# Transformer stack with forget-gated, differential and latent attention and gated feed-forwards

A Trainium2 kernel in Tile, and a series of changes to it. Each change is traced through the code, then its result is given.

The kernel keeps activations transposed, 128 features by 512 tokens per slab tile, and builds a Python list of items that `run` emits in turn. Each weight or attention product is done as three float32r matmuls on hi and lo parts, accumulated in one PSUM bank of an eight-slot pool. Weight chunks are loaded by DMA into `ws`, split into `wh` and `wl` by ScalarE and VectorE, and read by TensorE. Deferred work sits in `Chain` objects that `flush` advances item by item or that `finish` and `get` run on demand. Semaphores and slot waits come from Tile's record of which instruction writes and reads each tile.

## The inputs

The reference program's inputs, by name, type and shape:

~~~text
x: float32 [1, 512, 1024]
norm1_g: float32 [1, 1024]
w_in: float32 [1, 1024, 2056]
b_forget: float32 [1, 8]
w_pool: float32 [1, 4, 128, 128]
pool_scale: float32 [1, 512]
w_out: float32 [1, 1024, 1024]
norm2_g: float32 [1, 1024]
w_gate: float32 [1, 1024, 2816]
w_up: float32 [1, 1024, 2816]
w_down: float32 [1, 2816, 1024]
final_g: float32 [1024]
attn_norm_g_2: float32 [2, 1024]
ffn_norm_g_2: float32 [2, 1024]
da_w_qkv_2: float32 [1, 1024, 3072]
da_lam_q1_2: float32 [1, 64]
da_lam_k1_2: float32 [1, 64]
da_lam_q2_2: float32 [1, 64]
da_lam_k2_2: float32 [1, 64]
da_subln_g_2: float32 [1, 128]
da_w_o_2: float32 [1, 1024, 1024]
mla_w_in_2: float32 [1, 1024, 672]
mla_q_norm_g_2: float32 [1, 384]
mla_kv_norm_g_2: float32 [1, 256]
mla_w_uq_2: float32 [1, 384, 1536]
mla_w_ukv_2: float32 [1, 256, 2048]
mla_w_o_2: float32 [1, 1024, 1024]
ffn_w_up_2: float32 [2, 1024, 5632]
ffn_conv_w_2: float32 [2, 3, 5632]
ffn_conv_b_2: float32 [2, 5632]
ffn_w_down_2: float32 [2, 2816, 1024]
final_norm_g_2: float32 [1024]
~~~

## The kernel

This version passes the check below. Parts that the changes do not touch are left out, as marked.

~~~python
from contextlib import ExitStack
import concourse.bass as bass
import concourse.tile as tile
from concourse import mybir
from concourse._compat import with_exitstack
F32 = mybir.dt.float32
F32R = mybir.dt.float32r
I32 = mybir.dt.int32
AF = mybir.ActivationFunctionType
ALU = mybir.AluOpType
AX = mybir.AxisListType
PSUM = bass.MemoryType.PSUM
DRAM = bass.MemoryType.DRAM
T = 512
DM = 1024
KD = DM // 128
FF = 2816
NF = FF // 128
PARTS = ((0, 8), (8, 16), (16, 22))
NSLAB = 74
NEG = -1e30
EPS = 1e-6
LAMBDA_INIT = 0.8 - 0.6 * 1.0
STOP = None
GCOLS = {}
# ... lines 26 to 35 left out
NG = _gcols()
class Chunk:
    def __init__(self, ap):
        self.ap, self.w = ap, ap.shape[1]
        self.hi = self.lo = self.st = None
class Item:
    def __init__(self, fn, chunks=(), cost=0.0):
        self.fn, self.chunks, self.cost = fn, list(chunks), cost
class Chain:
    def __init__(self, kern, stages):
        self.k, self.st = kern, list(stages)
        self._book()
    def _book(self):
        if self.st:
            self.k.queue.append((self.k.tick + self.st[0][0], self))
    def step(self):
        if self.st:
            self.st.pop(0)[1]()
            self._book()
    def finish(self):
        while self.st:
            self.st.pop(0)[1]()
class Pair:
    def __init__(self):
        self.hi = self.lo = self.chain = None
    def get(self):
        if self.chain is not None:
            self.chain.finish()
        return self.hi, self.lo
class Acc:
    def __init__(self, kern, total, M=128):
        self.k, self.total, self.M, self.done, self.ps = kern, total, M, 0, None
    def add(self, wh, wl, h):
        if self.ps is None:
            self.ps = self.k.pj()
        first = self.done == 0
        self.done += 1
        self.k.mm3(self.ps[0:self.M, :], wh, wl, *h.get(), first, self.done == self.total)
class Kern:
    def __init__(self, ctx, tc, D, out):
        self.tc, self.nc, self.D, self.out = tc, tc.nc, D, out
        pool = lambda name, bufs, **k: ctx.enter_context(tc.tile_pool(name=name, bufs=bufs, **k))
        self.cp = pool("const", 1)
        self.slab = pool("slab", NSLAB)
        self.wsp = pool("ws", 3)
        self.whp = pool("wh", 4)
        self.wlp = pool("wl", 4)
        self.smp = pool("sm", 24)
        self.psp = pool("ps", 8, space=PSUM)
        self.dp = pool("dram", 1, space=DRAM)
        self.n = 0
        self.tick, self.queue = 0, []
    def S(self, dt=F32):
        self.n += 1
        return self.slab.tile([128, T], dt, tag="s", name=f"s{self.n}")
    def R(self):
        return self.S(F32R)
    def pj(self):
        self.n += 1
        return self.psp.tile([128, T], F32, tag="ps", name=f"ps{self.n}")
    def sm(self, w=4, dt=F32):
        self.n += 1
        return self.smp.tile([128, w], dt, tag=f"sm{w}", name=f"sm{self.n}")
    def g(self, name, k=0, n=1, p=128):
        o, _ = GCOLS[name]
        return self.gc[0:p, o + k:o + k + n]
    def mm3(self, out, wh, wl, ah, al, first, last):
        mm = self.nc.tensor.matmul
        mm(out, wh, ah, start=first, stop=False)
        mm(out, wh, al, start=False, stop=False)
        mm(out, wl, ah, start=False, stop=last)
    def lo(self, out, x, hi):
        self.nc.vector.tensor_tensor(out, x, hi.bitcast(F32), ALU.subtract)
    def split(self, x, scale=None, d=1, p=None, pre=()):
        p = Pair() if p is None else p
        def hi():
            p.hi = self.R()
            kw = {} if scale is None else {"scale": scale}
            self.nc.scalar.activation(p.hi, x, AF.Copy, **kw)
        def lo():
            p.lo = self.R()
            if scale is None:
                self.lo(p.lo, x, p.hi)
            else:
                self.nc.vector.scalar_tensor_tensor(p.lo, x, scale, p.hi.bitcast(F32), ALU.mult, ALU.subtract)
        if pre:
            p.chain = Chain(self, [*pre, (0, hi), (d, lo)])
        else:
            hi()
            p.chain = Chain(self, [(d, lo)])
        return p
    def flush(self):
        self.tick += 1
        while True:
            due = [e for e in self.queue if e[0] <= self.tick]
            if not due:
                return
            self.queue = [e for e in self.queue if e[0] > self.tick]
            for _, c in due:
                c.step()
    def rsqrt(self, src, n, w):
        V = self.nc.vector
        v, y, t = self.sm(w), self.sm(w), self.sm(w)
        V.tensor_scalar(v, src, 1.0 / n, EPS, ALU.mult, ALU.add)
        V.tensor_scalar(y.bitcast(I32), v.bitcast(I32), 1, None, ALU.logical_shift_right)
        V.tensor_scalar(y.bitcast(I32), y.bitcast(I32), -1, 0x5F3759DF, ALU.mult, ALU.add)
        for _ in range(3):
            V.scalar_tensor_tensor(t, y, -0.5, y, ALU.mult, ALU.mult)
            V.tensor_tensor(t, t, v, ALU.mult)
            V.scalar_tensor_tensor(y, t, 1.5, y, ALU.add, ALU.mult)
        return y
    def sums(self, acc):
        ps = self.pj()
        for j in range(4):
            self.nc.tensor.matmul(ps[:, j:j + 1], acc[:, j * 128:(j + 1) * 128], self.ones, start=True, stop=True)
        return ps[:, 0:4]
    def spread(self, col):
        ps = self.pj()
        for j in range(4):
            self.nc.tensor.matmul(
                ps[:, j * 128:(j + 1) * 128], col[:, j:j + 1].to_broadcast([128, 128]), self.ident,
                start=True, stop=True,
            )
        return ps
    def square_sum(self, acc, x, first, scale=None):
        nc = self.nc
        kw = {} if scale is None else {"scale": scale}
        if first:
            nc.scalar.activation(acc, x, AF.Square, **kw)
        else:
            sq = self.S()
            nc.scalar.activation(sq, x, AF.Square, **kw)
            nc.gpsimd.tensor_tensor(acc, acc, sq, ALU.add)
    def w_dma(self, c):
        self.n += 1
        c.st = self.wsp.tile([128, 1024], F32, tag="ws", name=f"ws{self.n}")
        self.nc.sync.dma_start(c.st[:, :c.w], c.ap)
    def w_hi(self, c):
        self.n += 1
        c.hi = self.whp.tile([128, 1024], F32R, tag="wh", name=f"wh{self.n}")
        self.nc.scalar.activation(c.hi[:, :c.w], c.st[:, :c.w], AF.Copy)
    def w_lo(self, c):
        self.n += 1
        c.lo = self.wlp.tile([128, 1024], F32R, tag="wl", name=f"wl{self.n}")
        self.nc.vector.tensor_tensor(c.lo[:, :c.w], c.st[:, :c.w], c.hi[:, :c.w].bitcast(F32), ALU.subtract)
    def run(self, items, NS=2):
        order, where, last = [], {}, {}
        for n, it in enumerate(items):
            for c in it.chunks:
                if id(c) not in where:
                    where[id(c)] = len(order)
                    order.append(c)
                last[id(c)] = n
        nd = nh = nl = 0
        cur = 0
        def his(n):
            nonlocal nd, nh
            while nh < len(order) and nh <= cur + NS and (nh < 4 or last[id(order[nh - 4])] < n):
                while nd <= nh:
                    self.w_dma(order[nd])
                    nd += 1
                self.w_hi(order[nh])
                nh += 1
        def los():
            nonlocal nd, nl
            while nl < nh:
                self.w_lo(order[nl])
                nl += 1
            while nd < len(order) and nd < nl + 3:
                self.w_dma(order[nd])
                nd += 1
        for n, it in enumerate(items):
            cur = max([where[id(c)] for c in it.chunks] + [cur])
            his(n)
            if nl <= cur:
                los()
            it.fn()
            self.flush()
            los()
            self.flush()
        while self.queue:
            self.flush()
    def wchunks(self, name):
        ap = self.D[name]
        return [Chunk(ap[i * 128:(i + 1) * 128, :]) for i in range(ap.shape[0] // 128)]
    def tile_items(self, specs, hs, defer=0, extra=(), grain=8):
        out = []
        extra = dict(extra)
        accs = []
        def part(a, s, lo, hi):
            ch, off, ks, M, done = s
            def fn():
                for q in range(lo, hi):
                    c0 = off + q * M
                    a.add(ch.hi[:, c0:c0 + M], ch.lo[:, c0:c0 + M], hs[ks[q]])
                if hi == len(ks):
                    done(a.ps)
            return Item(fn, [ch], (hi - lo) * 0.65)
        count = [0]
        def put(it):
            out.append(it)
            count[0] += 1
            out.extend(extra.pop(count[0], []))
        for s in specs:
            accs.append(Acc(self, len(s[2]), s[3]))
        for a, s in list(zip(accs, specs))[:defer]:
            put(part(a, s, 0, len(s[2]) - 1))
        for a, s in list(zip(accs, specs))[:defer]:
            put(part(a, s, len(s[2]) - 1, len(s[2])))
        for a, s in list(zip(accs, specs))[defer:]:
            for q in range(0, len(s[2]), grain):
                put(part(a, s, q, min(q + grain, len(s[2]))))
        for k in sorted(extra):
            out.extend(extra[k])
        return out
# ... lines 251 to 253 left out
            def fn():
                for t in range(t0, t0 + by):
                    if ci == 0:
                        ps[t] = self.pj()
                    for q in range(2):
                        hh, hl = hs[ks[2 * ci + q]].get()
                        ts = slice(t * 128, (t + 1) * 128)
                        wh, wl = c.hi[:, q * 512:(q + 1) * 512], c.lo[:, q * 512:(q + 1) * 512]
                        first = ci == 0 and q == 0
                        last = ci == len(chunks) - 1 and q == 1
                        mm = self.nc.tensor.matmul
                        mm(ps[t], hh[:, ts], wh, start=first, stop=False)
                        mm(ps[t], hh[:, ts], wl, start=False, stop=False)
                        mm(ps[t], hl[:, ts], wh, start=False, stop=last)
                    if ci == len(chunks) - 1:
                        done(t, ps[t])
# ... lines 270 to 273 left out
        def sq():
            if k == 0:
                st["acc"] = self.S()
            self.square_sum(st["acc"], x, k == 0)
            if g_sq is not None:
                if k == 0:
                    st["acc2"] = self.S()
                self.square_sum(st["acc2"], x, k == 0, scale=g_sq)
        st.setdefault("sq", []).append(Chain(self, [(2, sq)]))
    def norm_items(self, st, n=DM):
        def a():
            for c in st.get("sq", ()):
                c.finish()
            st["col"] = self.rsqrt(self.sums(st["acc"]), n, 4)
        def b():
            ps = self.spread(st["col"])
            st["b"] = self.S()
            self.nc.scalar.activation(st["b"], ps, AF.Copy)
        return [Item(a, cost=0.9)], [Item(b, cost=0.9)]
    def attn_steps(self, units, lag=2):
        nc, V = self.nc, self.nc.vector
        N = len(units)
        def logits(u, i):
            w = (i + 1) * 128
            lgs = []
            for qk in u["qk"]:
                lg = self.pj()
                qk(lg, i, w)
                lgs.append(lg)
            return lgs
        def expo(u, i, lgs):
            w = (i + 1) * 128
            P = []
            for lg in lgs:
                mx, nb, rs = self.sm(1), self.sm(1), self.sm(1)
                V.reduce_max(mx, lg[:, :w], AX.X)
                sc = u["scale"](i)
                if isinstance(sc, float):
                    V.tensor_scalar(nb, mx, -sc, None, ALU.mult)
                else:
                    V.scalar_tensor_tensor(nb, mx, -1.0, sc, ALU.mult, ALU.mult)
                p = self.S()
                nc.scalar.activation(p[:, :w], lg[:, :w], AF.Exp, bias=nb, scale=sc, accum_out=rs)
                P.append((p, rs))
            u.setdefault("E", {})[i] = P
        def weights(u, i):
            w = (i + 1) * 128
            P = u["E"].pop(i)
# ... lines 322 to 334 left out
        def trans(u, j):
# ... lines 336 to 341 left out
            def lo():
                pl = self.R()
                self.lo(pl[:, :w], tp[:, :w], ph[:, :w])
                u.setdefault("PT", {})[j] = (ph, pl)
            return lo
        def pv(u, j):
            if j == 0:
                u["pv"] = self.pj()
            ph, pl = u["PT"].pop(j)
            vh, vl = u["v"](j)
            w = (4 - j) * 128
            out = u["pv"][0:u["M"], j * 128:]
            mm = nc.tensor.matmul
            mm(out, vh, ph[:, :w], start=(j == 0), stop=False)
            mm(out, vh, pl[:, :w], start=False, stop=False)
            mm(out, vl, ph[:, :w], start=False, stop=(j == 3))
        LT = 4 + lag
        LP = LT + 2
        n_post = len(units[0].get("post", ()))
        steps = []
        for s in range(4 * N + LP + n_post):
            def at(x):
                return (units[x // 4], x % 4) if 0 <= x < 4 * N else None
            def fn(s=s):
                t, p, w, l = at(s - LT), at(s - LP), at(s - lag), at(s)
                lo = trans(*t) if t else None
                if w:
                    weights(*w)
                if p:
                    pv(*p)
                lgs = logits(*l) if l else None
                if l:
                    expo(*l, lgs)
                if lo:
                    lo()
                if p and p[1] == 3:
                    p[0]["done"](p[0]["pv"])
                for q in range(n_post):
                    e = at(s - LP - 1 - q)
                    if e and e[1] == 3:
                        e[0]["post"][q]()
            steps.append(Item(fn, cost=1.0))
        return steps
    def head_out(self, O, h, pv):
        n, r = h // 2, slice(64 * (h % 2), 64 * (h % 2) + 64)
        if h % 2 == 0:
            O[n] = Pair()
            O[n].hi, O[n].lo = self.R(), self.R()
        p = O[n]
        p.get()
        self.nc.scalar.activation(p.hi[r], pv[0:64], AF.Copy)
        p.chain = Chain(self, [(1, lambda: self.lo(p.lo[r], pv[0:64], p.hi[r]))])
    def weave(self, steps, fill):
        fs = [(a, b, it) for a, b, its in fill for it in its]
        tot, done, out = sum(f[2].cost for f in fs), 0.0, []
        for s, st in enumerate(steps):
            while fs and fs[0][1] is not None and fs[0][1] <= s:
                done += fs[0][2].cost
                out.append(fs.pop(0)[2])
            for q in range(len(fs) - 1, -1, -1):
                if fs[q][1] is not None and fs[q][1] <= s:
                    for f in fs[:q + 1]:
                        done += f[2].cost
# ... lines 405 to 413 left out
    def consts(self):
        nc, D = self.nc, self.D
        self.gc = self.cp.tile([128, NG], F32, name="gc")
        nc.scalar.dma_start(self.gc, D["gc"])
        self.cst = self.cp.tile([128, 128 + 128 + 64 + 8 + 8 + 128 + 64], F32, name="cst")
# ... lines 419 to 422 left out
        cr = self.cp.tile([128, 128 + 128 + 16 + 192], F32R, name="cr")
# ... lines 424 to 428 left out
        self.ones = self.cp.tile([128, 1], F32, name="ones")
        nc.vector.memset(self.ones, 1.0)
        self.lam4 = self.cp.tile([1, 256], F32, name="lam4")
        nc.scalar.dma_start(self.lam4, D["lam"])
        self.neglam = self.cp.tile([128, 1], F32, name="neglam")
        self.gg = self.cp.tile([128, 8], F32, name="gg")
        self.og = self.cp.tile([128, 1], F32, name="og")
    def tail_linear(self, wname, O, X, kgroup, defer, on_done):
        ch = self.wchunks(wname)
        def done(m):
            def f(ps):
                self.nc.vector.tensor_tensor(X[m], ps, X[m], ALU.add)
                if on_done:
                    on_done(m)
            return f
        return self.tile_items([(ch[m], 0, kgroup, 128, done(m)) for m in range(8)], O, defer=defer)
    def block1(self):
        nc, V = self.nc, self.nc.vector
        st = {"h": {}}
        items = []
        X = {}
        def load(k):
            X[k] = self.S()
            nc.sync.dma_start(X[k], self.D["xT"][k * 128:(k + 1) * 128, :])
        def first():
            for k in range(KD):
                load(k)
            self.consts()
            for k in range(KD):
                self.norm_in(st, k, X[k], self.g("norm1", k))
        items.append(Item(first))
        na, nb = self.norm_items(st)
        wq = self.wchunks("w_q")
        q, kk, v, cn, O, u = {}, {}, {}, {}, {}, {}
        def qk_done(dst, n):
            def f(ps):
                t = self.S()
                V.tensor_tensor(t, ps, st["b"], ALU.mult)
                dst[n] = self.split(t)
            return f
        def qk_spec(n):
            return [(wq[2 * n], 0, range(KD), 128, qk_done(q, n)), (wq[2 * n + 1], 0, range(KD), 128, qk_done(kk, n))]
        def f_done(ps):
            z, e, a = self.S(), self.S(), self.S()
            cn["a"] = a
            G = nc.gpsimd
            V.tensor_tensor(z[0:8], ps[0:8], st["b"][0:8], ALU.mult)
            V.tensor_scalar(z[0:8], z[0:8], self.g("bf", 0, 1, 8), None, ALU.add)
            V.scalar_tensor_tensor(e[0:8], z[0:8], -1.0, z[0:8], ALU.mult, ALU.min)
            nc.scalar.activation(e[0:8], e[0:8], AF.Exp)
            nc.scalar.activation(e[0:8], e[0:8], AF.Ln, bias=1.0)
            def scan():
                V.scalar_tensor_tensor(a[0:8], z[0:8], 0.0, e[0:8], ALU.min, ALU.subtract)
                d = 1
                while d < T:
                    x, b = cn["a"], self.S()
                    G.tensor_copy(b[0:8, 0:d], x[0:8, 0:d])
                    G.tensor_tensor(b[0:8, d:], x[0:8, d:], x[0:8, :T - d], ALU.add)
                    cn["a"], d = b, 2 * d
            def parts():
                x = cn["a"]
                c = cn["c"] = self.R()
                G.memset(c.bitcast(F32), 0.0)
                nc.scalar.activation(c[0:8], x[0:8], AF.Copy, scale=-8.0)
                nc.scalar.activation(c[64:72], x[0:8], AF.Copy, scale=-8.0)
                w = self.S()
                V.scalar_tensor_tensor(w[0:8], x[0:8], -8.0, c[0:8].bitcast(F32), ALU.mult, ALU.subtract)
                nc.scalar.activation(c[32:40], w[0:8], AF.Copy)
                nc.scalar.activation(c[96:104], w[0:8], AF.Copy)
            cn["ch"] = Chain(self, [(2, scan), (6, parts)])
        wf = self.wchunks("w_f")[0]
        items += self.tile_items(
            [*qk_spec(0), (wf, 0, range(KD), 8, f_done)], st["h"], defer=3, extra={2: na, 3: nb},
        )
        def v_done(t, ps):
            v[t] = self.split(ps, st["col"][:, t:t + 1])
        items += self.vnat_items(self.wchunks("w_v"), st["h"], range(KD), v_done)
        def unit(h):
            n, r = h // 2, slice(64 * (h % 2), 64 * (h % 2) + 64)
            def qk(lg, i, w):
                mm = nc.tensor.matmul
                ts = slice(i * 128, (i + 1) * 128)
                cn["ch"].finish()
                c = cn["c"]
                (qh, ql), (kh, kl) = q[n].get(), kk[n].get()
                mm(lg[:, :w], qh[r, ts], kh[r, :w], start=True, stop=False)
                mm(lg[:, :w], qh[r, ts], kl[r, :w], start=False, stop=False)
                mm(lg[:, :w], ql[r, ts], kh[r, :w], start=False, stop=False)
                mm(lg[:, :w], self.selP[r, h:h + 1].to_broadcast([64, 128]), c[r, :w], start=False, stop=False)
                mm(lg[:, :w], c[r, ts], self.selN[r, h:h + 1].to_broadcast([64, w]), start=False, stop=False)
                mm(lg[:, i * 128:w], self.identR, self.causR, start=False, stop=True)
            def done(pv):
                self.head_out(O, h, pv)
            return {"qk": [qk], "scale": lambda i: 0.125, "M": 64, "done": done,
                    "v": lambda j: [x[:, h * 64:(h + 1) * 64] for x in v[j].get()]}
        wu = self.wchunks("w_u")
        wp = self.wchunks("w_pool")[0]
        pooled = {}
        def u_done(gi):
            def f(ps):
                t = self.S()
                V.tensor_tensor(t, ps, st["b"], ALU.mult)
                a, d, W = t, 1, 2 << gi
                while d < W:
                    b = self.S()
                    nc.scalar.activation(b[:, 0:d], a[:, 0:d], AF.Copy)
                    nc.gpsimd.tensor_tensor(b[:, d:], a[:, d:], a[:, :T - d], ALU.add)
                    a, d = b, 2 * d
                o = self.S()
                V.scalar_tensor_tensor(o[:, 16:], a[:, 16:], 1.0 / W, t[:, 16:], ALU.mult, ALU.subtract)
                V.tensor_tensor(o[:, 0:16], a[:, 0:16], self.invc[:, gi * 16:gi * 16 + 16], ALU.mult)
                V.tensor_tensor(o[:, 0:16], o[:, 0:16], t[:, 0:16], ALU.subtract)
                pooled[gi] = self.split(o)
            return f
        u_items = self.tile_items([(wu[gi], 0, range(KD), 128, u_done(gi)) for gi in range(4)], st["h"], grain=4)
        def mix_done(gi):
            def f(ps):
                O[4 + gi] = self.split(ps, self.g("pscale", gi))
            return f
        mix_items = self.tile_items([(wp, gi * 128, [gi], 128, mix_done(gi)) for gi in range(4)], pooled)
        def reload():
            for k in range(KD):
                load(k)
# ... lines 552 to 561 left out
    def ffn(self, X, st, kind, layer, on_x):
# ... lines 563 to 575 left out
            def taps():
                V.scalar_tensor_tensor(c[:, 1:], t[:, :T - 1], cw(1), c[:, 1:], ALU.mult, ALU.add)
                V.scalar_tensor_tensor(c[:, 2:], t[:, :T - 2], cw(0), c[:, 2:], ALU.mult, ALU.add)
            return c, [(2, taps)]
        def scaled(ps):
            t = self.S()
            V.tensor_tensor(t, ps, st["b"], ALU.mult)
            return t, []
        def g_done(f):
            def fn(ps):
                t, stages = scaled(ps) if kind == "glu" else conv(ps, f)
                s = self.S()
                tmp[f] = s, Chain(self, [*stages, (0, lambda: nc.scalar.activation(s, t, AF.Silu))])
            return fn
        def u_done(f):
            def fn(ps):
                t, stages = scaled(ps) if kind == "glu" else conv(ps, 22 + f)
                s, ch = tmp.pop(f)
                a = self.S()
                def mul():
                    ch.finish()
                    V.tensor_tensor(a, s, t, ALU.mult)
                A[f] = self.split(a, pre=[*stages, (0, mul)], d=2)
            return fn
        for p, (f0, f1) in enumerate(PARTS):
# ... lines 601 to 608 left out
            last = p == len(PARTS) - 1
            def done(m, last=last):
                def f(ps):
                    V.tensor_tensor(X[m], ps, X[m], ALU.add)
                    if last:
                        on_x(m)
                return f
            items += self.tile_items([(wdn[m], 0, range(f0, f1), 128, done(m)) for m in range(8)], A, defer=2)
        return items
    def rope(self, ps, C, Sn, half, p=None, fac=None, post=()):
        nc, V = self.nc, self.nc.vector
        x, s, a = self.S(), self.S(), self.S()
        if fac is None:
            nc.scalar.activation(x, ps, AF.Copy)
        else:
            V.tensor_tensor(x, ps, fac(), ALU.mult)
        p = Pair() if p is None else p
        def mix():
            V.stream_shuffle(s, x, [(j + half) % (2 * half) if j < 2 * half else j for j in range(32)])
            nc.gpsimd.tensor_tensor(a, x, C(), ALU.mult)
            V.tensor_tensor(s, s, Sn(), ALU.mult)
        def add():
            V.tensor_tensor(a, a, s, ALU.add)
        return self.split(a, p=p, pre=[(1, mix), (1, add)])
    def chunk_mask(self, lg, i, w):
        self.nc.tensor.matmul(lg[:, w - 64:w], self.rowR, self.negR, start=False, stop=True)
    def diff(self, X, st):
        nc, V = self.nc, self.nc.vector
        items, q, kk, v, O, tb, sb = [], {}, {}, {}, {}, {}, {}
        xd = self.dp.tile([DM, T], F32, name="xd0")
        def na():
# ... lines 640 to 645 left out
            r2 = self.rsqrt(ms, DM, 4)
            col = self.sm()
            V.tensor_tensor(col, r1, r2, ALU.mult)
            st["r1"], st["col"] = r1, col
            col8 = self.cp.tile([128, 4], F32, name="col8")
            V.tensor_scalar(col8, col, 0.125, None, ALU.mult)
            colp = self.cp.tile([128, 4], F32, name="colp")
            V.tensor_copy(colp, col)
            st["col8"], st["colp"] = col8, colp
        def nb():
            ps = self.spread(st["colp"])
            b = self.S()
            nc.scalar.activation(b, ps, AF.Copy)
            tb["Ck"], tb["Sk"] = self.S(), self.S()
            nc.gpsimd.tensor_tensor(tb["Ck"], tb["Cq"], b, ALU.mult)
            nc.gpsimd.tensor_tensor(tb["Sk"], tb["Sq"], b, ALU.mult)
            ps1 = self.spread(st["r1"])
            b1 = self.S()
            nc.scalar.activation(b1, ps1, AF.Copy)
            for k in range(KD):
                V.scalar_tensor_tensor(X[k], X[k], self.g("final", k), b1, ALU.mult, ALU.mult)
                nc.scalar.dma_start(xd[k * 128:(k + 1) * 128, :], X[k])
        def tables():
            for n, nm in (("Cq", "cos_da"), ("Sq", "sin_da")):
                tb[n] = self.S()
                nc.sync.dma_start(tb[n], self.D[nm])
            t = self.S()[:, 0:128]
            V.tensor_tensor(t[0:1], self.lam4[:, 0:128], self.lam4[:, 128:256], ALU.mult)
            r = self.sm()
            V.reduce_sum(r[0:1, 0:1], t[0:1, 0:64], AX.X)
            V.reduce_sum(r[0:1, 1:2], t[0:1, 64:128], AX.X)
            e = self.sm()
            nc.scalar.activation(e[0:1, 0:2], r[0:1, 0:2], AF.Exp)
            V.tensor_tensor(e[0:1, 2:3], e[0:1, 1:2], e[0:1, 0:1], ALU.subtract)
            V.tensor_scalar(e[0:1, 3:4], e[0:1, 2:3], -LAMBDA_INIT, None, ALU.add)
            ps = self.pj()
            nc.tensor.matmul(ps[:, 0:1], self.onesrow, e[0:1, 3:4], start=True, stop=True)
            V.tensor_copy(self.neglam, ps[:, 0:1])
            V.tensor_scalar(self.og, self.g("subln"), 1.0 - LAMBDA_INIT, None, ALU.mult)
        items.append(Item(tables))
        wq = self.wchunks("da_qk")
        def qk_done(dst, n, key):
            def f(ps):
                dst[n] = self.rope(ps, lambda: tb["C" + key], lambda: tb["S" + key], 8)
            return f
        def qk_spec(n):
            return [(wq[2 * n], 0, range(KD), 128, qk_done(q, n, "q")),
                    (wq[2 * n + 1], 0, range(KD), 128, qk_done(kk, n, "k"))]
        def v_items(half):
            def done(t, ps):
                v[t, half] = self.split(ps, st["colp"][:, t:t + 1])
            return self.vnat_items(self.wchunks(f"da_v{half}"), st["h"], range(KD), done, by=4 - 2 * half)
        items += self.tile_items(qk_spec(0), st["h"], defer=2, extra={1: [Item(na, cost=2.0)], 2: [Item(nb, cost=2.0)]})
        items += v_items(0)
        def unit(h):
            def sub(c):
                r = slice(64 * c, 64 * c + 64)
                def qk(lg, i, w):
                    mm = nc.tensor.matmul
                    ts = slice(i * 128, (i + 1) * 128)
                    (qh, ql), (kh, kl) = q[h].get(), kk[h].get()
                    mm(lg[:, :w], qh[r, ts], kh[r, :w], start=True, stop=False)
                    mm(lg[:, :w], qh[r, ts], kl[r, :w], start=False, stop=False)
                    mm(lg[:, :w], ql[r, ts], kh[r, :w], start=False, stop=False)
                    self.chunk_mask(lg, i, w)
                return qk
            def done(pv):
                o = self.S()
                nc.scalar.activation(o, pv, AF.Copy)
                sq = self.S()
                nc.scalar.activation(sq, o, AF.Square)
                sb[h] = [o, sq]
            def stats():
                sb[h].append(self.rsqrt(self.sums(sb[h][1]), 128, 4))
            def norm():
                o, _, col = sb.pop(h)
                V.scalar_tensor_tensor(o, o, self.og, self.spread(col), ALU.mult, ALU.mult)
                O[h] = self.split(o)
# ... lines 724 to 727 left out
        def reload():
            for k in range(KD):
                X[k] = self.S()
                nc.sync.dma_start(X[k], xd[k * 128:(k + 1) * 128, :])
# ... lines 732 to 738 left out
        items += self.tail_linear("da_o1", O, X, range(4, 8), 3,
                                  lambda m: self.norm_in(nst, m, X[m], self.g("ffn0", m)))
        return items, nst
    def mla(self, X, st, xd):
        nc, V = self.nc, self.nc.vector
        items, c, v, O, tb, Q, Kr, kn = [], {}, {}, {}, {}, {}, {}, {}
        na, nb = self.norm_items(st)
        stq, stk = {}, {}
        def tables():
            for n, nm in (("C", "cos_mla"), ("S", "sin_mla")):
                tb[n] = self.S()
                nc.sync.dma_start(tb[n], self.D[nm])
        items.append(Item(tables))
        win = self.wchunks("mla_in")
        def c_done(n):
            def f(ps):
                t = self.S()
                V.tensor_tensor(t, ps, st["b"], ALU.mult)
                s, first, gn = (stq, n == 0, self.g("qn", n)) if n < 3 else (stk, n == 3, self.g("kvn", n - 3))
                c[n] = self.split(t, gn)
                if first:
                    s["acc"] = self.S()
                self.square_sum(s["acc"], t, first)
            return f
        def kpe_done(ps):
            kn["pe"] = self.rope(ps, lambda: tb["C"], lambda: tb["S"], 16, fac=lambda: st["b"])
        order = [3, 4, 0, 1, 2, 5]
        specs = [(win[n], 0, range(KD), 128, c_done(n) if n < 5 else kpe_done) for n in order]
        items += self.tile_items(specs, st["h"], defer=2, extra={1: na, 2: nb})
        def kv_stats():
            col = self.rsqrt(self.sums(stk["acc"]), 256, 4)
            stk["col"] = self.cp.tile([128, 4], F32, name="kvcol")
            V.tensor_copy(stk["col"], col)
        def kv_b():
            ps = self.spread(stk["col"])
            stk["b"] = self.S()
            nc.scalar.activation(stk["b"], ps, AF.Copy)
        def q_stats():
            col = self.rsqrt(self.sums(stq["acc"]), 384, 4)
            stq["col"] = self.cp.tile([128, 4], F32, name="qcol")
            V.tensor_scalar(stq["col"], col, float(96 ** -0.5), None, ALU.mult)
        items += [Item(kv_stats), Item(q_stats)]
        wuq, wk = self.wchunks("mla_uq"), self.wchunks("mla_uk")
        def v_items(half):
            def done(t, ps):
                v[t, half] = self.split(ps, stk["col"][:, t:t + 1])
            return self.vnat_items(self.wchunks(f"mla_v{half}"), c, [3, 4], done, by=4 - 2 * half)
        items += v_items(0)
        items.append(Item(kv_b))
        def pe_done(p):
            def f(ps):
                rp = self.rope(ps, lambda: tb["C"], lambda: tb["S"], 16)
                for h in range(4 * p, 4 * p + 4):
                    Q[h] = Pair()
                    Q[h].hi, Q[h].lo = self.R(), self.R()
                def move():
                    rh, rl = rp.get()
                    for h in range(4 * p, 4 * p + 4):
                        r = slice(32 * (h % 4), 32 * (h % 4) + 32)
                        nc.sync.dma_start(Q[h].hi[64:96].bitcast(F32), rh[r].bitcast(F32))
                        nc.sync.dma_start(Q[h].lo[64:96].bitcast(F32), rl[r].bitcast(F32))
                kn["q", p] = Chain(self, [(6, move)])
            return f
        def qn_done(n):
            def f(ps):
                for e in range(2):
                    nc.scalar.activation(Q[2 * n + e].hi[0:64], ps[64 * e:64 * e + 64], AF.Copy)
                def lo():
                    for e in range(2):
                        self.lo(Q[2 * n + e].lo[0:64], ps[64 * e:64 * e + 64], Q[2 * n + e].hi[0:64])
                Q[2 * n].chain = Q[2 * n + 1].chain = Chain(self, [(1, lo)])
            return f
        def kn_done(n):
            def f(ps):
                ts = []
                pe = kn["pe"].get()
                for e in range(2):
                    t, p = self.S(), Pair()
                    p.hi, p.lo = self.R(), self.R()
                    Kr[2 * n + e] = p
                    nc.sync.dma_start(p.hi[64:96].bitcast(F32), pe[0][64:96].bitcast(F32))
                    nc.sync.dma_start(p.lo[64:96].bitcast(F32), pe[1][64:96].bitcast(F32))
                    r = slice(64 * e, 64 * e + 64)
                    V.tensor_tensor(t[0:64], ps[r], stk["b"][r], ALU.mult)
                    nc.scalar.activation(p.hi[0:64], t[0:64], AF.Copy)
                    ts.append(t)
                def lo():
                    for e in range(2):
                        p = Kr[2 * n + e]
                        self.lo(p.lo[0:64], ts[e][0:64], p.hi[0:64])
                Kr[2 * n].chain = Kr[2 * n + 1].chain = Chain(self, [(1, lo)])
            return f
        def group(p):
            pe = (wuq[2 * p], 0, [0, 1, 2], 128, pe_done(p))
            n0 = (wuq[2 * p], 384, [0, 1, 2], 128, qn_done(2 * p))
            n1 = (wuq[2 * p + 1], 0, [0, 1, 2], 128, qn_done(2 * p + 1))
            k0 = (wk[p], 0, [3, 4], 128, kn_done(2 * p))
            k1 = (wk[p], 256, [3, 4], 128, kn_done(2 * p + 1))
            return self.tile_items([pe, n0, k0], c), self.tile_items([n1, k1], c)
        def unit(h):
            def qk(lg, i, w):
                mm = nc.tensor.matmul
                ts = slice(i * 128, (i + 1) * 128)
                kn["q", h // 4].finish()
                (qh, ql), (kh, kl) = Q[h].get(), Kr[h].get()
                r = slice(0, 96)
                mm(lg[:, :w], qh[r, ts], kh[r, :w], start=True, stop=False)
                mm(lg[:, :w], qh[r, ts], kl[r, :w], start=False, stop=False)
                mm(lg[:, :w], ql[r, ts], kh[r, :w], start=False, stop=False)
                self.chunk_mask(lg, i, w)
            def done(pv):
                self.head_out(O, h, pv)
            hs = slice((h % 8) * 64, (h % 8) * 64 + 64)
            return {"qk": [qk], "scale": lambda i: stq["col"][:, i:i + 1], "M": 64, "done": done,
                    "v": lambda j: [x[:, hs] for x in v[j, h // 8].get()]}
        gr = {p: group(p) for p in range(4)}
        items += gr[0][0] + gr[0][1]
        def reload():
            for k in range(KD):
                X[k] = self.S()
                nc.sync.dma_start(X[k], xd[k * 128:(k + 1) * 128, :])
        w1 = self.tail_linear("mla_o0", O, X, range(0, 4), 0, None)
        vi = v_items(1)
# ... lines 862 to 865 left out
        items += self.tail_linear("mla_o1", O, X, range(4, 8), 3,
                                  lambda m: self.norm_in(nst, m, X[m], self.g("ffn1", m)))
        return items, nst
    def finish(self, X, acc):
        nc, V = self.nc, self.nc.vector
        stt = {}
        def a():
            stt["col"] = self.rsqrt(self.sums(acc["acc"]), DM, 4)
        def b():
            ps = self.spread(stt["col"])
            b = self.S()
            nc.scalar.activation(b, ps, AF.Copy)
            for k in range(KD):
                V.scalar_tensor_tensor(X[k], X[k], self.g("final2", k), b, ALU.mult, ALU.mult)
                nc.sync.dma_start(self.out[k * 128:(k + 1) * 128, :], X[k])
        return [Item(a), Item(b)]
    def dump(self, X):
        def f():
            for k in range(KD):
                self.nc.sync.dma_start(self.out[k * 128:(k + 1) * 128, :], X[k])
        return [Item(f)]
    def program(self):
        nc, V = self.nc, self.nc.vector
        self.onesrow = self.cp.tile([1, 128], F32, name="onesrow")
        nc.vector.memset(self.onesrow, 1.0)
        items, X, st = self.block1()
        if STOP == "a1":
            return items + self.dump(X)
        st2 = {"h": {}}
        def to_diff(m):
            if m == 0:
                o = GCOLS["final"][0]
                p = GCOLS["attn0"][0]
                V.tensor_tensor(self.gg, self.gc[:, o:o + 8], self.gc[:, p:p + 8], ALU.mult)
            self.norm_in(st2, m, X[m], self.gg[:, m:m + 1], self.g("final", m))
        items += self.ffn(X, st, "glu", 0, to_diff)
        if STOP == "f1":
            return items + self.dump(X)
        it, st3 = self.diff(X, st2)
        items += it
        if STOP == "a2":
            return items + self.dump(X)
        st4 = {"h": {}}
        xd = self.dp.tile([DM, T], F32, name="xd1")
        def to_mla(m):
            self.norm_in(st4, m, X[m], self.g("attn1", m))
            nc.scalar.dma_start(xd[m * 128:(m + 1) * 128, :], X[m])
        items += self.ffn(X, st3, "conv", 0, to_mla)
        if STOP == "f2":
            return items + self.dump(X)
        it, st5 = self.mla(X, st4, xd)
        items += it
        if STOP == "a3":
            return items + self.dump(X)
        st6 = {}
        def last(m):
            if m == 0:
                st6["acc"] = self.S()
            self.square_sum(st6["acc"], X[m], m == 0)
        items += self.ffn(X, st5, "conv", 1, last)
        return items + self.finish(X, st6)
@with_exitstack
def body(ctx: ExitStack, tc: tile.TileContext, D, out):
    k = Kern(ctx, tc, D, out)
    if True:
        k.run(k.program())
def _pack(w, m=128):
    import numpy as np
    K, M = w.shape
    return np.ascontiguousarray(w.reshape(K // 128, 128, M // m, m).transpose(2, 1, 0, 3).reshape(M // m * 128, -1))
def _pack_nat(w):
    import numpy as np
    K, M = w.shape
    return np.ascontiguousarray(w.reshape(K // 256, 2, 128, M).transpose(0, 2, 1, 3).reshape(K // 256 * 128, 2 * M))
def _cols(v):
    return v.reshape(-1, 128).T
def _layout(I):
    import numpy as np
    f = np.float32
    A = {}
# ... lines 946 to 956 left out
    def down(name, m):
        for p, (f0, f1) in enumerate(PARTS):
            A[f"{name}_p{p}"] = _pack(m[f0 * 128:f1 * 128])
# ... lines 960 to 1014 left out
    def rope_tab(rot, period):
        inv = (f(500000.0) ** (-np.arange(0, rot, 2, dtype=f) / f(rot))).astype(f)
        ang = np.arange(T, dtype=f)[:, None] * inv[None, :]
        c, s = np.cos(ang).astype(f).T, np.sin(ang).astype(f).T
        C, Sn = np.ones((period, T), f), np.zeros((period, T), f)
        h = rot // 2
        C[0:h] = C[h:rot] = c
        Sn[0:h], Sn[h:rot] = -s, s
        return np.tile(C, (128 // period, 1)), np.tile(Sn, (128 // period, 1))
# ... lines 1024 to 1026 left out
def kernel(**inputs):
# ... lines 1028 to 1033 left out
    for name, a in arrays.items():
        feed["in_" + name] = a
        D[name] = nc.dram_tensor("in_" + name, a.shape, mybir.dt.from_np(a.dtype), kind="ExternalInput").ap()
    out = nc.dram_tensor("out_T", (DM, T), F32, kind="ExternalOutput").ap()
# ... lines 1038 to 1042 left out
~~~

## The check

Each version is built for the chip and then run in the instruction-level simulator with its race detector on. The run must end, and the outputs must be finite and agree with the reference within bounds. A version can fail by a data race (a PSUM bank conflict among them), a semaphore race, a deadlock, NaN or inf, wrong values, a read of memory that it has not written, or a refusal by the build. The simulator fills memory that was never written with NaN and refuses most reads of bytes that still belong to an earlier tile. Tile gives a tile its slot at its first write; tiles of one tag take their slots in the order in which the code first writes them, while other ready work may be reordered; a deadlock over slots is found when the kernel is built.

## Change 1, to the kernel above

~~~diff
--- before.py
+++ after.py
@@ -80,7 +80,7 @@
         self.wsp = pool("ws", 3)
         self.whp = pool("wh", 4)
         self.wlp = pool("wl", 4)
-        self.smp = pool("sm", 24)
+        self.smp = pool("sm", 12)
         self.psp = pool("ps", 8, space=PSUM)
         self.dp = pool("dram", 1, space=DRAM)
         self.n = 0
~~~

The change gives pool smp 12 slots per tag in place of 24, so sm1 and sm4 tiles rotate through half as many buffers. Two things are to be checked: whether each rs tile of tag sm1 is read by weights before the write that needs its slot, and whether each sm4 column kept past rsqrt, such as st["col"], has its last read before its slot is needed again.

Per logit tile, `expo` takes `mx`, `nb` and `rs`. `mx` is read by the write of `nb`, `nb` by the Exp activation, and that activation writes `rs`. The pair waits in `u["E"]` until `P = u["E"].pop(i)` in `weights`, two steps later at `lag=2`, and `weights(*w)` stands above `expo(*l, lgs)`. With two logit tiles a step, the first `rs` of step s is followed by 3 tiles of its own step and 6 of the next. That is 10 of the tiles that `expo` takes, counting itself, and only 4 of them are `rs` tiles still held; any scratch that the left-out lines of `weights` take has the other 8 slots to share with `mx` and `nb`.

`rsqrt` takes `v`, `y` and `t`, and only `y` outlives it. In block1 `st["col"]` is read by `spread` and by `v_done`, both queued before the next block's statistics. In diff, `r1` is followed by three tiles of the second `rsqrt`, by `col` and by any that the left-out lines of `na` take; `nb` then reads `r1`, while `col` is copied to the const tile `colp`. The column that `stats` appends to `sb[h]` is read when `norm` pops it, and each head's `stats` takes three sm4 tiles. In mla the columns are copied to `kvcol` and `qcol`. Each last read precedes the need for its slot.

Verdict: it passes the check.

Result: the version passed the check.

## Change 2, to the kernel above

This one passes the check and is taken as given; a later change starts from it.

~~~diff
--- before.py
+++ after.py
@@ -927,7 +927,7 @@
 @with_exitstack
 def body(ctx: ExitStack, tc: tile.TileContext, D, out):
     k = Kern(ctx, tc, D, out)
-    if True:
+    with tc.manual_schedule():
         k.run(k.program())
 def _pack(w, m=128):
     import numpy as np
~~~

## Change 3, on top of change 2

~~~diff
--- before.py
+++ after.py
@@ -80,7 +80,7 @@
         self.wsp = pool("ws", 3)
         self.whp = pool("wh", 4)
         self.wlp = pool("wl", 4)
-        self.smp = pool("sm", 24)
+        self.smp = pool("sm", 12)
         self.psp = pool("ps", 8, space=PSUM)
         self.dp = pool("dram", 1, space=DRAM)
         self.n = 0
@@ -170,14 +170,13 @@
         self.n += 1
         c.st = self.wsp.tile([128, 1024], F32, tag="ws", name=f"ws{self.n}")
         self.nc.sync.dma_start(c.st[:, :c.w], c.ap)
-    def w_hi(self, c):
+    def w_split(self, c):
         self.n += 1
         c.hi = self.whp.tile([128, 1024], F32R, tag="wh", name=f"wh{self.n}")
-        self.nc.scalar.activation(c.hi[:, :c.w], c.st[:, :c.w], AF.Copy)
-    def w_lo(self, c):
-        self.n += 1
         c.lo = self.wlp.tile([128, 1024], F32R, tag="wl", name=f"wl{self.n}")
-        self.nc.vector.tensor_tensor(c.lo[:, :c.w], c.st[:, :c.w], c.hi[:, :c.w].bitcast(F32), ALU.subtract)
+        st = c.st
+        self.nc.scalar.activation(c.hi[:, :c.w], st[:, :c.w], AF.Copy)
+        self.nc.vector.tensor_tensor(c.lo[:, :c.w], st[:, :c.w], c.hi[:, :c.w].bitcast(F32), ALU.subtract)
     def run(self, items, NS=2):
         order, where, last = [], {}, {}
         for n, it in enumerate(items):
@@ -186,32 +185,26 @@
                     where[id(c)] = len(order)
                     order.append(c)
                 last[id(c)] = n
-        nd = nh = nl = 0
-        cur = 0
-        def his(n):
-            nonlocal nd, nh
-            while nh < len(order) and nh <= cur + NS and (nh < 4 or last[id(order[nh - 4])] < n):
-                while nd <= nh:
+        nd = ns = 0
+        cur = -1
+        def ahead(n):
+            nonlocal nd, ns
+            while nd < len(order) and nd < ns + 3:
+                self.w_dma(order[nd])
+                nd += 1
+            while ns < len(order) and ns <= max(cur, 0) + NS and (ns < 4 or last[id(order[ns - 4])] <= n):
+                self.w_split(order[ns])
+                ns += 1
+                if nd < len(order):
                     self.w_dma(order[nd])
                     nd += 1
-                self.w_hi(order[nh])
-                nh += 1
-        def los():
-            nonlocal nd, nl
-            while nl < nh:
-                self.w_lo(order[nl])
-                nl += 1
-            while nd < len(order) and nd < nl + 3:
-                self.w_dma(order[nd])
-                nd += 1
         for n, it in enumerate(items):
             cur = max([where[id(c)] for c in it.chunks] + [cur])
-            his(n)
-            if nl <= cur:
-                los()
+            if n == 0 or ns <= cur:
+                ahead(n - 1)
             it.fn()
             self.flush()
-            los()
+            ahead(n)
             self.flush()
         while self.queue:
             self.flush()
@@ -370,10 +363,10 @@
                 if p:
                     pv(*p)
                 lgs = logits(*l) if l else None
+                if lo:
+                    lo()
                 if l:
                     expo(*l, lgs)
-                if lo:
-                    lo()
                 if p and p[1] == 3:
                     p[0]["done"](p[0]["pv"])
                 for q in range(n_post):
~~~

The change merges w_hi and w_lo into w_split, replaces his and los by ahead, halves smp to 12 slots, and emits lo before expo. Two things are to be checked: whether ahead splits every chunk before its item and reuses ws, wh and wl slots only after their last readers, and whether 12 slots cover the sm1 and sm4 tiles alive together.

`ahead` issues `w_dma` for chunk nd while `nd < ns + 3`, and once more after each `ns += 1`. Chunk nd - 3 is therefore always split already, and `w_split` emits both readers of its `ws` tile: three loads in three slots. A split needs `last[id(order[ns - 4])] <= n`, and `ahead(n)` stands after `it.fn()` while `ahead(n - 1)` stands before item n. All matmuls on the chunk four back are thus emitted. Before an item, `ns <= cur` forces the call, which runs to cur + 2 if the guard lets it. Three chunks stay open at `defer=3`, two in a `group`, four in `vnat_items` over eight k blocks. Four slots hold them, and `his(n)` in the passing version stopped at this same condition, so the guard does not stop short of `cur`.

In code order `weights` pops the `rs` tiles of step s - 2 before `expo` of step s. At most 2 from step s - 1 and 6 new sm1 tiles then stand in 12 slots, which leaves 4 for any scratch in the left-out lines of `weights`. `rsqrt` leaves one sm4 column of its three; `r1`, the second `rsqrt` and `col` make five, plus any in the left-out lines of `na`, before `nb` reads `r1`. Moving `lo` above `expo` takes no sm tile.

Verdict: it passes the check.

Result: the version passed the check.

## Change 4, on top of change 3

~~~diff
--- before.py
+++ after.py
@@ -662,7 +662,7 @@
             for n, nm in (("Cq", "cos_da"), ("Sq", "sin_da")):
                 tb[n] = self.S()
                 nc.sync.dma_start(tb[n], self.D[nm])
-            t = self.S()[:, 0:128]
+            t = self.sm(128)
             V.tensor_tensor(t[0:1], self.lam4[:, 0:128], self.lam4[:, 128:256], ALU.mult)
             r = self.sm()
             V.reduce_sum(r[0:1, 0:1], t[0:1, 0:64], AX.X)
~~~

The change takes the scratch tile t in tables of diff from sm(128), a new tag of smp, instead of a slice of a slab tile. Two things are to be checked: whether the twelve slots of tag sm128 fit in SBUF beside the other pools, and whether every element of t that the two reduce_sum calls read has been written.

Tiles are padded to 32 bytes per partition. The new tag costs 12 x 512 bytes, and sm1 and sm4 cost 12 x 32 each, so `smp` needs 6,912 bytes. `slab` takes 74 x 2,048, `ws` 3 x 4,096, `wh` and `wl` 4 x 4,096 each: 192 KiB together. The Trainium skill's page "SBUF — State Buffer" gives about 208 KiB usable, so 16 KiB remain for `smp` and `const`. Of the printed `const` tiles, `cst` is 2,112 bytes, `cr` 1,856, `lam4` 1,024, `onesrow` 512, and eight small tiles 256: 5,760 in all. That leaves 3,712 bytes, 928 fp32 columns, for `gc`. Its printed gain names take at most 8 columns each, and three taps for 44 conv blocks in two layers would be 264. The slots fit.

`lam4` is `[1, 256]`. The `V.tensor_tensor` on `t[0:1]` multiplies its columns 0:128 by 128:256 and writes all 128 columns of row 0. The two `V.reduce_sum` calls read `t[0:1, 0:64]` and `t[0:1, 64:128]`, exactly that row. Rows 1 to 127 stay unwritten and have no part in either sum.

Verdict: it passes the check.

Result: the version passed the check.

## Change 5, on top of change 3

~~~diff
--- before.py
+++ after.py
@@ -81,7 +81,10 @@
         self.whp = pool("wh", 4)
         self.wlp = pool("wl", 4)
         self.smp = pool("sm", 12)
-        self.psp = pool("ps", 8, space=PSUM)
+        self.pjp = pool("pj", 3, space=PSUM)
+        self.lgp = pool("lg", 2, space=PSUM)
+        self.tpp = pool("tp", 2, space=PSUM)
+        self.pvp = pool("pv", 1, space=PSUM)
         self.dp = pool("dram", 1, space=DRAM)
         self.n = 0
         self.tick, self.queue = 0, []
@@ -92,7 +95,7 @@
         return self.S(F32R)
     def pj(self):
         self.n += 1
-        return self.psp.tile([128, T], F32, tag="ps", name=f"ps{self.n}")
+        return self.pjp.tile([128, T], F32, tag="pj", name=f"pj{self.n}")
     def sm(self, w=4, dt=F32):
         self.n += 1
         return self.smp.tile([128, w], dt, tag=f"sm{w}", name=f"sm{self.n}")
@@ -144,8 +147,11 @@
             V.tensor_tensor(t, t, v, ALU.mult)
             V.scalar_tensor_tensor(y, t, 1.5, y, ALU.add, ALU.mult)
         return y
-    def sums(self, acc):
-        ps = self.pj()
+    def tp(self):
+        self.n += 1
+        return self.tpp.tile([128, T], F32, tag="tp", name=f"tp{self.n}")
+    def sums(self, acc, ps=None):
+        ps = self.pj() if ps is None else ps
         for j in range(4):
             self.nc.tensor.matmul(ps[:, j:j + 1], acc[:, j * 128:(j + 1) * 128], self.ones, start=True, stop=True)
         return ps[:, 0:4]
@@ -662,7 +668,7 @@
             for n, nm in (("Cq", "cos_da"), ("Sq", "sin_da")):
                 tb[n] = self.S()
                 nc.sync.dma_start(tb[n], self.D[nm])
-            t = self.S()[:, 0:128]
+            t = self.sm(128)
             V.tensor_tensor(t[0:1], self.lam4[:, 0:128], self.lam4[:, 128:256], ALU.mult)
             r = self.sm()
             V.reduce_sum(r[0:1, 0:1], t[0:1, 0:64], AX.X)
~~~

The change splits psp into pools pj, lg, tp and pv of 3, 2, 2 and 1 slots, points pj() at pjp, adds tp() and an optional ps to sums, and takes t from sm(128). Two things are to be checked: whether pj's slots cover tile_items' open accumulators plus the spread tile at defer=3, and whether they cover the ps[t] tiles vnat_items holds open.

In block1 `tile_items` runs at `defer=3`: the two `wq` specs and `wf` each open an `Acc`, which takes a `pj()` tile at its first `add` and stops after seven of eight steps. `extra={2: na, 3: nb}` puts `na` after the second, where `sums` borrows the third slot until `rsqrt` has read it. The `wf` accumulator then takes that slot, so 3 of 3 are held when `nb` calls `spread`, which asks `pj()` for a fourth tile.

That tile needs an accumulator released. The eighth steps are emitted behind `nb`, and the reader that would free a slot is `V.tensor_tensor(t, ps, st["b"], ALU.mult)`. `st["b"]` is the copy of the tile `spread` is waiting to write, so the circle closes. The weight stream stops too: chunk 4's split needs chunk 0's `wh` slot, which waits on an eighth step, so chunk 7's load has no `ws` slot.

A second fault is diff's `v_items(0)`: `by=4` opens `ps[0]` to `ps[3]` at `ci == 0` and closes them at the fourth chunk. Block1 comes first in the code.

Verdict: it deadlocks.

Result: the version deadlocked.

~~~text
DeadlockException: Deadlock detected!
Tile ws57_314 (needed by I-315, InstDMACopy from kernel.py::178) is waiting for a slot of tag 'ws' of pool 'ws' (bufs=3); all of that tag's slots are held by ws45_250, ws7_109, ws9_115.
Tile pj51_294 (needed by I-295, InstMatmult from kernel.py::161) is waiting for a slot of tag 'pj' of pool 'pj' (bufs=3); all of that tag's slots are held by pj42_202, pj43_224, pj50_272.
If the tiles on a line above must be live at the same time, raise bufs= for their tag or give some of them another tag.
  line 1037, in kernel: with tile.TileContext(nc) as tc:
~~~

## Change 6, on top of change 3

~~~diff
--- before.py
+++ after.py
@@ -462,36 +462,32 @@
         def qk_spec(n):
             return [(wq[2 * n], 0, range(KD), 128, qk_done(q, n)), (wq[2 * n + 1], 0, range(KD), 128, qk_done(kk, n))]
         def f_done(ps):
-            z, e, a = self.S(), self.S(), self.S()
-            cn["a"] = a
-            G = nc.gpsimd
+            z, e = self.S(), self.S()
             V.tensor_tensor(z[0:8], ps[0:8], st["b"][0:8], ALU.mult)
             V.tensor_scalar(z[0:8], z[0:8], self.g("bf", 0, 1, 8), None, ALU.add)
             V.scalar_tensor_tensor(e[0:8], z[0:8], -1.0, z[0:8], ALU.mult, ALU.min)
             nc.scalar.activation(e[0:8], e[0:8], AF.Exp)
             nc.scalar.activation(e[0:8], e[0:8], AF.Ln, bias=1.0)
-            def scan():
-                V.scalar_tensor_tensor(a[0:8], z[0:8], 0.0, e[0:8], ALU.min, ALU.subtract)
-                d = 1
-                while d < T:
-                    x, b = cn["a"], self.S()
-                    G.tensor_copy(b[0:8, 0:d], x[0:8, 0:d])
-                    G.tensor_tensor(b[0:8, d:], x[0:8, d:], x[0:8, :T - d], ALU.add)
-                    cn["a"], d = b, 2 * d
-            def parts():
-                x = cn["a"]
-                c = cn["c"] = self.R()
-                G.memset(c.bitcast(F32), 0.0)
-                nc.scalar.activation(c[0:8], x[0:8], AF.Copy, scale=-8.0)
-                nc.scalar.activation(c[64:72], x[0:8], AF.Copy, scale=-8.0)
-                w = self.S()
-                V.scalar_tensor_tensor(w[0:8], x[0:8], -8.0, c[0:8].bitcast(F32), ALU.mult, ALU.subtract)
-                nc.scalar.activation(c[32:40], w[0:8], AF.Copy)
-                nc.scalar.activation(c[96:104], w[0:8], AF.Copy)
-            cn["ch"] = Chain(self, [(2, scan), (6, parts)])
+            a = self.S()
+            V.scalar_tensor_tensor(a[0:8], z[0:8], 0.0, e[0:8], ALU.min, ALU.subtract)
+            d = 1
+            while d < T:
+                b = self.S()
+                nc.scalar.activation(b[0:8, 0:d], a[0:8, 0:d], AF.Copy)
+                V.tensor_tensor(b[0:8, d:], a[0:8, d:], a[0:8, :T - d], ALU.add)
+                a, d = b, 2 * d
+            c = self.R()
+            V.memset(c.bitcast(F32), 0.0)
+            nc.scalar.activation(c[0:8], a[0:8], AF.Copy, scale=-8.0)
+            nc.scalar.activation(c[64:72], a[0:8], AF.Copy, scale=-8.0)
+            w = self.S()
+            V.scalar_tensor_tensor(w[0:8], a[0:8], -8.0, c[0:8].bitcast(F32), ALU.mult, ALU.subtract)
+            nc.scalar.activation(c[32:40], w[0:8], AF.Copy)
+            nc.scalar.activation(c[96:104], w[0:8], AF.Copy)
+            cn["c"] = c
         wf = self.wchunks("w_f")[0]
         items += self.tile_items(
-            [*qk_spec(0), (wf, 0, range(KD), 8, f_done)], st["h"], defer=3, extra={2: na, 3: nb},
+            [*qk_spec(0), (wf, 0, range(KD), 8, f_done)], st["h"], defer=2, extra={1: na, 2: nb},
         )
         def v_done(t, ps):
             v[t] = self.split(ps, st["col"][:, t:t + 1])
@@ -501,7 +497,6 @@
             def qk(lg, i, w):
                 mm = nc.tensor.matmul
                 ts = slice(i * 128, (i + 1) * 128)
-                cn["ch"].finish()
                 c = cn["c"]
                 (qh, ql), (kh, kl) = q[n].get(), kk[n].get()
                 mm(lg[:, :w], qh[r, ts], kh[r, :w], start=True, stop=False)
@@ -662,7 +657,7 @@
             for n, nm in (("Cq", "cos_da"), ("Sq", "sin_da")):
                 tb[n] = self.S()
                 nc.sync.dma_start(tb[n], self.D[nm])
-            t = self.S()[:, 0:128]
+            t = self.sm(128)
             V.tensor_tensor(t[0:1], self.lam4[:, 0:128], self.lam4[:, 128:256], ALU.mult)
             r = self.sm()
             V.reduce_sum(r[0:1, 0:1], t[0:1, 0:64], AX.X)
~~~

The change moves the scan and the building of c into f_done on ScalarE and VectorE, sets defer=2 with extra={1: na, 2: nb}, and takes t in tables from sm(128). Two things are to be checked: whether st["b"] is written before any done function that reads it is emitted, and whether the twelve sm128 slots fit in SBUF beside the other pools.

`defer=2` gives this emission order: seven q steps, `na` at count 1, seven kk steps, `nb` at count 2, then the two eighth steps, then the whole `wf` spec. `nb` emits the activation that writes `st["b"]`. `done` is called only when `hi == len(ks)`, so `qk_done` and `f_done` are emitted below it. With q, kk and the spread tile, three of eight `ps` slots are in use. Inside `f_done` each doubling reads `a` and writes a fresh `b`, so two scan tiles are live at a time. The memset writes all 128 rows of `c` before `cn["c"] = c`, so `qk` finds every row of its 64 written.

For SBUF, twelve sm128 tiles take 6,144 bytes, and sm1 and sm4 take 384 each: 6,912. `slab` takes 148 KiB, `ws` 12, `wh` and `wl` 16 each: 192 of about 208 KiB usable. Of the last 16 KiB, `cst`, `cr`, `lam4`, `onesrow` and eight 32-byte tiles take 5,760 bytes. The remaining 3,712 hold 928 columns of `gc`, against gains of at most 8 columns a name and 264 conv taps.

Verdict: it passes the check.

Result: the version passed the check.
